# Four-branch layer: state-space, two convolution branches and attention, merged, projected, normalised

A Trainium2 kernel in Tile, and a series of changes to it. Each change is traced through the code, then its result is given.

The kernel handles 320 tokens (256 prompt tokens and 8 samples of 8) and streams weight units through the rotating buffers of `wpipe`, splitting each into a high and a low F32R part for three matmul passes per tile. The main loop in `run` issues these passes into `psm` banks, while generators such as `ssd_group`, `att_gen` and `cf_gen` are advanced between units and share the five `psb` banks through `take` and `give`. Short-lived [128, 320] tiles come from the 36-buffer `slots` pool, and phases A, D and B each have their own pool, which `done` closes before opening the next. Python-level keys in `self.R` order the code that is emitted, and Tile adds the semaphores and slot waits. At the end the squares of the output are summed per token on TensorE, a reciprocal root is spread over the partitions, and `self.h` is scaled and stored.

## The inputs

The reference program's inputs, by name, type and shape:

~~~text
x_prompt: float32 [1, 256, 2048]
x_sample: float32 [8, 8, 2048]
state_ssm: float32 [1, 8, 16, 64, 128]
state_conv_ssm: float32 [1, 8, 3, 2048]
state_conv_cf: float32 [1, 8, 30, 1024]
state_conv_sc: float32 [1, 8, 2, 1024]
cache_k: float32 [1, 8, 128, 4, 64]
cache_v: float32 [1, 8, 128, 4, 64]
norm_w: float32 [1, 2048]
w_in: float32 [1, 2048, 21008]
ssm_conv_w: float32 [1, 4, 2048]
ssm_conv_b: float32 [1, 2048]
ssm_dt_bias: float32 [1, 16]
ssm_a_log: float32 [1, 16]
ssm_d: float32 [1, 16]
ssm_norm_w: float32 [1, 1024]
w_out_ssm: float32 [1, 1024, 2048]
cf_conv_w: float32 [1, 31, 1024]
cf_conv_b: float32 [1, 1024]
cf_ln_w: float32 [1, 1024]
cf_ln_b: float32 [1, 1024]
w_out_cf: float32 [1, 1024, 2048]
sc_conv_w: float32 [1, 3, 1024]
w_out_sc: float32 [1, 1024, 2048]
att_sinks: float32 [1, 16]
w_out_att: float32 [1, 1024, 2048]
w_o: float32 [1, 2048, 2048]
final_norm_w: float32 [2048]
~~~

## The kernel

This version passes the check below. Parts that the changes do not touch are left out, as marked.

~~~python
from contextlib import ExitStack
import numpy as np
import concourse.bacc as bacc
import concourse.bass as bass
import concourse.tile as tile
from concourse import mybir
from concourse.bass_utils import run_bass_kernel_spmd
F32 = mybir.dt.float32
F32R = mybir.dt.float32r
AF = mybir.ActivationFunctionType
ALU = mybir.AluOpType
MUL, ADD, SUB, MAX, MIN = ALU.mult, ALU.add, ALU.subtract, ALU.max, ALU.min
PSUM = bass.MemoryType.PSUM
P = 128
T = 320
TP = 256
NB = 8
TS = 8
DM = 2048
UNIT = 1024
NEG = -1.0e30
ATT_BLOCKS = ((0, 0, 64), (64, 0, 128), (128, 0, 192), (192, 64, 256))
COL_Z, COL_XS, COL_B, COL_C, COL_DT = 0, 1024, 2048, 2560, 3072
COL_A, COL_GLU, COL_CFG = 3088, 4112, 5136
COL_GB, COL_GC, COL_SV, COL_SCG = 6160, 7184, 8208, 9232
COL_Q, COL_K, COL_V, COL_AG, COL_M = 10256, 11280, 11536, 11792, 12816
def pair_heads(j):
    kvp, rep = j // 4, j % 4
    return (2 * kvp) * 4 + rep, (2 * kvp + 1) * 4 + rep
def pair_perm(j):
    h0, h1 = pair_heads(j)
    return np.concatenate([np.arange(h0 * 64, h0 * 64 + 64), np.arange(h1 * 64, h1 * 64 + 64)])
ATT_PERM = np.concatenate([pair_perm(j) for j in range(8)])
def out_jobs(branch):
    seq = [("m", branch, 0)]
    for j in range(16):
        if j < 15:
            seq.append(("m", branch, j + 1))
        seq.append(("o", branch, j))
    return seq
# ... lines 41 to 59 left out
IN_COL = {"B": COL_B, "C": COL_C, "xs": COL_XS, "z": COL_Z, "k": COL_K, "v": COL_V, "gc": COL_GC, "sv": COL_SV,
          "gb": COL_GB, "scg": COL_SCG, "a": COL_A, "glu": COL_GLU, "cfg": COL_CFG}
BRANCH = {"A": 0, "B": 1, "C": 2, "D": 3}
def n_units(job):
    return 0 if job[0] == "dt" else (1 if job[0] == "o" else 2)
# ... lines 65 to 126 left out
def feat(v, n):
    return np.ascontiguousarray(v.reshape(n, P).T)
# ... lines 129 to 181 left out
OUTS = {
# ... lines 183 to 192 left out
class Builder:
    def __init__(self, nc, tc, ctx, ins, outs, layout):
        self.nc, self.tc, self.ctx, self.i, self.o, self.layout = nc, tc, ctx, ins, outs, layout
        self.cost = {"v": 0.0, "a": 0.0, "t": 0.0}
        self.R = {}
        self.gens = []
        self.banks = 5
        self.uid = 0
        self.busy = set()
        self.queue = []
    def pool(self, name, bufs=1, space=None):
        kw = {} if space is None else {"space": space}
        return self.tc.tile_pool(name=name, bufs=bufs, **kw)
    def nm(self, s):
        self.uid += 1
        return f"{s}_{self.uid}"
    def slot(self, nm="s", dt=F32):
        return self.ps_.tile([P, T], dt, tag="s", name=self.nm(nm))
    def bank(self, nm="b"):
        return self.pb_.tile([P, 512], F32, tag="b", name=self.nm(nm))
    def tile(self, pool, shape, tag, dt=F32, bufs=None):
        kw = {} if bufs is None else {"bufs": bufs}
        return pool.tile(shape, dt, tag=tag, name=self.nm(tag), **kw)
    @staticmethod
    def n(ap):
        r = 1
        for d in ap.shape[1:]:
            r *= d
        return r
    def vcost(self, out, *scalars):
        self.cost["v"] += self.n(out) / 0.96 + 69 + 60 * sum(not isinstance(x, (int, float)) for x in scalars)
    def vtt(self, out, a, b, op):
        self.vcost(out)
        self.nc.vector.tensor_tensor(out=out, in0=a, in1=b, op=op)
    def vts(self, out, a, s1, s2, op0, op1=None):
        self.vcost(out, s1)
        if op1 is None:
            self.nc.vector.tensor_scalar(out=out, in0=a, scalar1=s1, scalar2=None, op0=op0)
        else:
            self.nc.vector.tensor_scalar(out=out, in0=a, scalar1=s1, scalar2=s2, op0=op0, op1=op1)
    def vstt(self, out, a, s, b, op0, op1):
        self.vcost(out, s)
        self.nc.vector.scalar_tensor_tensor(out=out, in0=a, scalar=s, in1=b, op0=op0, op1=op1)
    def vcopy(self, out, a):
        self.vcost(out)
        self.nc.vector.tensor_copy(out=out, in_=a)
    def vrec(self, out, a):
        self.cost["v"] += self.n(out) * 8 / 0.96 + 69
        self.nc.vector.reciprocal(out=out, in_=a)
    def act(self, out, a, func, **kw):
        self.cost["a"] += self.n(out) / 1.2 + 92 + 93 * sum(not isinstance(v, (int, float)) for v in kw.values())
        self.nc.scalar.activation(out=out, in_=a, func=func, **kw)
    def acopy(self, out, a):
        self.cost["a"] += self.n(out) / 1.2 + 92
        self.nc.scalar.copy(out=out, in_=a)
    def ptt(self, out, a, b, op):
        self.nc.gpsimd.tensor_tensor(out=out, in0=a, in1=b, op=op)
    def pcopy(self, out, a):
        self.nc.gpsimd.tensor_copy(out=out, in_=a)
    def mm(self, out, lhsT, rhs, start=True, stop=True, share=1):
        n, m = self.n(rhs), self.n(lhsT)
        if lhsT.dtype == F32R:
            self.cost["t"] += max(n / 2.4, m / 1.2) + 3
        else:
            self.cost["t"] += 2 * max(n / 1.2, m / 1.2) / share + 5
        self.nc.tensor.matmul(out, lhsT=lhsT, rhs=rhs, start=start, stop=stop)
    def tr(self, out, in_):
        self.cost["t"] += 110
        k = in_.shape[0]
        self.nc.tensor.transpose(out, in_, self.C("ident")[0:k, 0:k])
    def store(self, out, in_):
        self.nc.gpsimd.dma_start(out=out, in_=in_)
    def C(self, name):
        key, o, w = self.layout[name]
        return self.ct[key][:, o:o + w]
    def take(self, k):
        while self.banks < k:
            yield None
        self.banks -= k
    def give(self, k):
        self.banks += k
    def wait(self, *keys):
        while not all(k in self.R for k in keys):
            yield None
    def lock(self, key):
        while key in self.busy:
            yield None
        self.busy.add(key)
    def unlock(self, key):
        self.busy.discard(key)
    def spawn(self, prio, name, gen):
        self.uid += 1
        self.gens.append((prio, self.uid, name, gen))
        self.gens.sort(key=lambda t: t[:2])
    def later(self, fn):
        self.queue.append(fn)
    def keep_warm(self, n):
        bk = self.bank("warm")
        for _ in range(n):
            self.nc.tensor.matmul(bk[:, 0:P], lhsT=self.ones, rhs=self.ones, start=True, stop=True)
    def token_sums(self, acc):
        bk = self.bank("sum")
        for c, t0 in enumerate((0, 128, 192)):
            self.mm(bk[:, c:c + 1], acc[:, t0:t0 + 128], self.ones[:, 0:1])
        return bk
    def rsqrt_cols(self, bk, scale, eps):
        ms, r, t = (self.tile(self.pc_, [P, 3], f"r{k}") for k in range(3))
        if isinstance(eps, float):
            self.vts(ms, bk[:, 0:3], scale, eps, MUL, ADD)
        else:
            self.vstt(ms, bk[:, 0:3], scale, eps, MUL, ADD)
        self.act(r, ms, AF.Sqrt)
        self.vrec(r, r)
        self.vstt(t, r, -0.5, r, MUL, MUL)
        self.vtt(t, t, ms, MUL)
        self.vstt(r, t, 1.5, r, ADD, MUL)
        return r
    def spread(self, cols):
        bk = self.bank("spr")
        ident = self.C("ident")
        for c, (t0, i0, n) in enumerate(((0, 0, 128), (128, 0, 128), (256, 64, 64))):
            self.mm(bk[:, t0:t0 + n], cols[:, c:c + 1].to_broadcast([P, P]), ident[:, i0:i0 + n])
        return bk
    def rms_gen(self, acc, scale, eps, dst):
        yield from self.take(1)
        bk = self.bank("sum")
        self.mm(bk[:, 0:T], self.ones, acc)
        yield None
        ms, t = self.slot("ms"), self.slot("nt")
        self.vts(ms, bk[:, 0:T], scale, eps, MUL, ADD)
        self.give(1)
        self.act(dst, ms, AF.Ln)
        self.act(dst, dst, AF.Exp, scale=-0.5)
        yield None
        self.vstt(t, dst, -0.5, dst, MUL, MUL)
        yield 0
        self.vtt(t, t, ms, MUL)
        yield 0
        self.vstt(dst, t, 1.5, dst, ADD, MUL)
    @staticmethod
    def b8(ap):
        return ap[:, TP:T].rearrange("p (b t) -> p b t", t=TS)
    @staticmethod
    def bt(ap, t):
        return ap.rearrange("p (b t) -> p b t", t=t)
    def silu_gate(self, g, sg):
        self.act(sg, g, AF.Sigmoid)
        self.ptt(g, g, sg, MUL)
    def dt_evac(self, ps):
        lo = self.slot("dtlo")[0:16]
        x = self.tile(self.pa_, [16, 384], "E", bufs=2)
        self.nc.gpsimd.memset(x[:, T:384], 0.0)
        self.acopy(lo, ps[32:48, 0:T])
        def rest():
            self.vtt(x[:, 0:T], ps[0:16, 0:T], lo, ADD)
            self.vtt(x[:, 0:T], x[:, 0:T], self.rs[0:16], MUL)
            self.give(1)
            self.R["dt_x"] = x
        self.later(rest)
    def dt_gen(self):
        pa, C = self.pa_, self.C
        yield from self.wait("dt_x")
        xr = self.R.pop("dt_x")
        yield from self.take(1)
        bk = self.bank("dtT")
        for c in range(3):
            self.tr(bk[:, 16 * c:16 * c + 16], xr[:, 128 * c:128 * c + 128])
        na = self.tile(pa, [P, 16], "na")
        self.act(na, C("a_log"), AF.Exp)
        yield None
        x, e, s, t, q = (self.tile(pa, [P, 3, 16], f"d{k}") for k in range(5))
        dt = self.tile(pa, [P, 3, 16], "dt")
        self.vtt(x, bk[:, 0:48].rearrange("p (c h) -> p c h", c=3), C("dt_bias").unsqueeze(1).to_broadcast([P, 3, 16]), ADD)
        self.give(1)
        yield 0
        self.vts(e, x, -1.0, None, MUL)
        yield 0
        self.vtt(e, e, x, MIN)
# ... lines 371 to 400 left out
        st = self.tile(pa, [P, 384], "E", bufs=2)
        self.nc.gpsimd.memset(st, 0.0)
        scs = self.tile(pa, [48, T], "scs", F32R)
        self.act(scs, C("scan")[0:48], AF.Copy, scale=0.0)
        self.id2 = self.tile(pa, [48, 16], "id2", F32R)
        self.acopy(self.id2, C("id2")[0:48])
        self.ones48 = self.tile(pa, [48, 64], "ones48", F32R)
# ... lines 408 to 441 left out
        tok = self.tile(pa, [P, 3, 96], "tok")
        e01 = self.tile(pa, [P, 2, 16], "e01")
        dl = self.tile(pa, [P, 16, NB], "dl")
        dte = self.tile(pa, [P, 3, 16], "dte")
# ... lines 446 to 451 left out
    def conv_raw(self, ci, ps):
        while self.raw == 4:
            self.advance({"v": 1e18}, only=("conv0", "conv1"))
        self.raw += 1
        cb = self.tile(self.pa_, [P, 347], "cb", bufs=4)
        self.nc.gpsimd.memset(cb[:, 0:3], 0.0)
        sv = self.bt(cb[:, 259:347], 11)
        self.pcopy(sv[:, :, 0:3], self.bt(self.C("conv_s")[:, ci * 24:ci * 24 + 24], 3))
        self.vtt(cb[:, 3:259], ps[:, 0:TP], self.rs[:, 0:TP], MUL)
        self.vtt(sv[:, :, 3:11], self.b8(ps), self.b8(self.rs), MUL)
        self.R["cb", ci] = cb
    def conv_lane(self, lane):
# ... lines 464 to 466 left out
        for ci in order[lane::2]:
# ... lines 468 to 472 left out
            acc = self.tile(self.pa_, [P, 347], "cv", bufs=4)
# ... lines 474 to 483 left out
            sg = self.tile(self.pa_, [P, 347], "cv", bufs=4)
            self.act(sg[:, 0:344], a, AF.Sigmoid)
            x = self.tile(self.pa_, [P, T], "cx", bufs=8)
            self.ptt(x[:, 0:TP], acc[:, 0:TP], sg[:, 0:TP], MUL)
            self.ptt(self.b8(x), c11(acc), c11(sg), MUL)
            self.R["cx", ci] = x
            self.raw -= 1
            yield 0
    def z_evac(self, ct, ps):
        z = self.slot("z")
        self.vtt(z, ps, self.rs, MUL)
        self.later(lambda: self.silu_gate(z, self.slot("zs")))
        self.R["z", ct] = z
    def ssd_group(self, g):
        pa, C = self.pa_, self.C
        Rk = ("cx", 8 + g), ("cx", 12 + g), ("cx", 2 * g), ("cx", 2 * g + 1)
        if g:
            yield from self.wait(("gdone", g - 1))
        h0 = self.tile(pa, [P, 2, NB, P], "h0")
        for q in range(2):
            self.nc.gpsimd.dma_start(out=h0[:, q].rearrange("p b c -> p (b c)"), in_=self.i["h0"][2 * g + q])
        yield from self.wait("cst", *Rk)
        Bt, Ct, x0, x1 = (self.R.pop(k) for k in Rk)
        xt = (x0, x1)
        cst, dt, dte, scs = (self.R[k] for k in ("cst", "dt", "dte", "scs"))
        hs = slice(4 * g, 4 * g + 4)
        sd = self.slot("sd", F32R)[0:48, 0:256]
        self.ptt(sd.rearrange("p (h l) -> p h l", h=4), scs[:, TP:T].bitcast(F32).unsqueeze(1).to_broadcast([48, 4, 64]),
                 self.id2[:, hs].bitcast(F32).unsqueeze(2).to_broadcast([48, 4, 64]), MUL)
        yield from self.take(4)
        b1, b2, b3, b4 = (self.bank(n) for n in ("xT", "xTs", "BT", "CB"))
        for c in range(2):
            for q in range(2):
# ... lines 517 to 521 left out
        self.tr(b3[:, 128:256], Bt[:, 128:256])
        self.mm(b3[0:64, 256:512], self.ones48, sd)
        self.mm(b4[:, 0:256], Bt[:, 0:128], Ct[:, 0:256])
        self.mm(b4[:, 256:384], Bt[:, 128:256], Ct[:, 128:256])
        self.mm(b4[0:64, 384:448], Bt[:, TP:T], Ct[:, TP:T])
        tokm = self.tile(pa, [64, 4, 64], "tokm")
        self.ptt(tokm, cst[0:64, 2, hs].unsqueeze(2).to_broadcast([64, 4, 64]),
                 C("negblk")[0:64].unsqueeze(1).to_broadcast([64, 4, 64]), ADD)
        self.R["pre", g] = d = dict(xt=xt, Ct=Ct, h0=h0)
        self.spawn(2, f"W{g}", self.ssd_w(g))
# ... lines 532 to 534 left out
        Es = self.tile(pa, [64, 4, 64], "Es")
# ... lines 536 to 538 left out
        CBs = self.tile(pa, [64, 64], "CBs")
        self.acopy(CBs, b4[0:64, 384:448])
        cb = self.tile(pa, [P, 3, P], "cbm")
        v3 = b4[:, 0:384].rearrange("p (c l) -> p c l", c=3)
        self.vtt(cb[:, 0:3:2], v3[:, 0:3:2], C("tri").unsqueeze(1).to_broadcast([P, 2, P]), MUL)
        self.acopy(cb[:, 1], v3[:, 1])
        d["cb"] = cb
        xf = self.tile(pa, [P, 2, 4, 64], "xf")
        self.vtt(xf, b1.rearrange("p (c h d) -> p c h d", c=2, h=4),
                 dt[:, 0:2, hs].unsqueeze(3).to_broadcast([P, 2, 4, 64]), MUL)
        xfs = self.tile(pa, [64, 4, 64], "xfs")
        self.vtt(xfs, h4(b2[0:64, 0:256]), dt[0:64, 2, hs].unsqueeze(2).to_broadcast([64, 4, 64]), MUL)
        d.update(xf=xf, xfs=xfs, Es=Es)
        BT = self.tile(pa, [P, 2, P], "BT")
        self.acopy(BT.rearrange("p c n -> p (c n)"), b3[:, 0:256])
        Bst = self.tile(pa, [96, 2, P], "Bst", F32R)
        for u in range(2):
            own = slice(32 * u, 32 * u + 32)
            self.acopy(Bst[own, u], b2[own, 256:384])
            self.acopy(Bst[64:96, u], b2[own, 256:384])
        yield None
        for u in range(2):
            own, other = slice(32 * u, 32 * u + 32), slice(32 - 32 * u, 64 - 32 * u)
            self.vtt(Bst[other, u], b2[own, 256:384], Bst[own, u].bitcast(F32), SUB)
        self.give(4)
        self.vtt(Es, Es, CBs.unsqueeze(1).to_broadcast([64, 4, 64]), MUL)
        d["ready"] = True
        xd = self.tile(pa, [P, 2, 4, 64], "xd")
        xds = self.slot("xds")[0:64, 0:256]
        for c in range(2):
            self.ptt(xd[:, c], xf[:, c], dte[:, c, hs].unsqueeze(2).to_broadcast([P, 4, 64]), MUL)
        self.ptt(h4(xds), xfs, dte[0:64, 2, hs].unsqueeze(2).to_broadcast([64, 4, 64]), MUL)
        yield None
        bm = self.tile(pa, [96, NB, P], "bm", F32R)
        for u in range(2):
            self.ptt(bm[:, 4 * u:4 * u + 4], Bst[:, u].bitcast(F32).unsqueeze(1).to_broadcast([96, 4, P]),
                     C("bmask")[0:96].unsqueeze(2).to_broadcast([96, 4, P]), MUL)
        xst = self.tile(pa, [96, 2, 256], "xst", F32R)
        for u in range(2):
            own, other = slice(32 * u, 32 * u + 32), slice(32 - 32 * u, 64 - 32 * u)
            self.acopy(xst[own, u], xds[own])
            self.acopy(xst[other, u], xds[own])
        yield None
        for u in range(2):
            own = slice(32 * u, 32 * u + 32)
            self.vtt(xst[64:96, u], xds[own], xst[own, u].bitcast(F32), SUB)
        yield from self.take(1)
        bp = self.bank("ps")
        for c in range(2):
            self.mm(bp[:, 0:256], BT[:, c], xd[:, c].rearrange("p h d -> p (h d)"), start=c == 0, stop=c == 1)
        yield None
        po = self.slot("po")[:, 0:256]
        self.acopy(po, bp[:, 0:256])
        self.store(self.o["p_ssm"][g], po)
        self.give(1)
        yield from self.wait(("W", g))
        dl = self.R["dl"]
        for q in range(2):
            for r in range(2):
                hv = h0[:, q, :, 64 * r:64 * r + 64]
                self.ptt(hv, hv, dl[:, 4 * g + 2 * q + r].unsqueeze(2).to_broadcast([P, NB, 64]), MUL)
        for bq in range(4):
            yield from self.take(1)
            bs = self.bank("hs")
            for k in range(2):
                b = 2 * bq + k
                self.mm(bs[:, k * 256:k * 256 + 256], bm[:, b], xst[:, b // 4])
            yield None
            v4 = bs.rearrange("p (b q c) -> p b q c", b=2, q=2)
            for q in range(2):
                hv = h0[:, q, 2 * bq:2 * bq + 2]
                self.vtt(hv, hv, v4[:, :, q], ADD)
            self.give(1)
            yield 0
        for q in range(2):
            self.store(self.o["s_ssm"][2 * g + q], h0[:, q].rearrange("p b c -> p (b c)"))
        yield from self.wait(("acc", 2 * g), ("acc", 2 * g + 1))
        self.R["gdone", g] = True
    def ssd_w(self, g):
        d, e01 = self.R["pre", g], self.R["e01"]
        Ct, h0 = d["Ct"], d["h0"]
        yield from self.take(1)
        bw = self.bank("W")
        for half in range(2):
            for b4 in range(4):
                off = TP + (8 * b4 if half == 0 else 8 * (4 + b4) - 24)
                self.mm(bw[32 * b4:32 * b4 + 32, 256 * half:256 * half + 256], Ct[:, off:off + 32],
                        h0[:, :, 4 * half + b4], share=4)
        self.R["W", g] = True
        yield None
        w = self.tile(self.pa_, [P, 4, 64], "Wsb")
        for k in range(4):
            self.act(w[:, k], bw[:, 64 * k:64 * k + 64], AF.Copy, scale=e01[:, 0, 4 * g + k:4 * g + k + 1])
        yield None
        for k in range(4):
            self.vstt(w[:, k], bw[:, 256 + 64 * k:320 + 64 * k], e01[:, 1, 4 * g + k:4 * g + k + 1], w[:, k], MUL, ADD)
        self.give(1)
        d["w"] = [w[:, 2 * q:2 * q + 2].rearrange("p k c -> p (k c)") for q in range(2)]
    def ssd_pair(self, ct):
        pa, C = self.pa_, self.C
        g, q = ct // 2, ct % 2
        d = self.R["pre", g]
        x = d["xt"][q]
        cst, scs = self.R["cst"], self.R["scs"]
        yield from self.take(1)
        bc = self.bank("cs")
        for r in range(2):
            h = 2 * ct + r
            self.mm(bc[:, 256 * r:256 * r + 256], self.id2[:, h:h + 1].to_broadcast([48, P]), scs[:, 0:TP])
        yield None
        while "ready" not in d or "w" not in d:
            yield None
        cb, xf, xfs, Es = d["cb"], d["xf"], d["xfs"], d["Es"]
        e = self.tile(pa, [P, 2, 3, P], "E", bufs=2)
        for r in range(2):
            h = 2 * ct + r
            o = 256 * r
            self.vts(e[:, r, 0], bc[:, o:o + 128], cst[:, 0, h:h + 1], 0.0, ADD, MIN)
            self.act(e[:, r, 1], bc[:, o + 128:o + 256], AF.Exp, bias=cst[:, 0, 32 + h:33 + h])
            self.vts(e[:, r, 2], bc[:, o + 128:o + 256], cst[:, 1, h:h + 1], 0.0, ADD, MIN)
            yield 0
        self.act(e[:, :, 0:3:2], e[:, :, 0:3:2], AF.Exp)
        self.give(1)
        yield None
        ef = e.rearrange("p r c l -> p r (c l)")
        self.vtt(ef, ef, cb.rearrange("p c l -> p (c l)").unsqueeze(1).to_broadcast([P, 2, 384]), MUL)
        yield None
        yield from self.take(1)
        by = self.bank("y")
        o = (slice(0, 64), slice(64, 128))
        for r in range(2):
            self.mm(by[o[r], 0:256], xf[:, 0, 2 * q + r], e[:, r, 0:2].rearrange("p c l -> p (c l)"), stop=False, share=2)
        for r in range(2):
            self.mm(by[o[r], 128:256], xf[:, 1, 2 * q + r], e[:, r, 2], start=False, share=2)
        for r in range(2):
            self.mm(by[o[r], TP:T], xfs[:, 2 * q + r], Es[:, 2 * q + r], share=2)
        self.tr(by[:, T:T + 128], d["w"][q])
        yield None
        y = self.slot("y")
        self.vstt(y, x, C("d_skip")[:, ct:ct + 1], by[:, 0:T], MUL, ADD)
        for u in range(2):
            yb = self.b8(y)[:, 4 * u:4 * u + 4]
            self.vtt(yb, yb, self.bt(by[:, T:T + 128], 32)[:, :, 24 * u:24 * u + 8], ADD)
        self.give(1)
        self.cx += 2
        self.R["acc", ct] = True
# ... lines 685 to 694 left out
    def a_final(self):
        yield from self.wait(*[("y", ct) for ct in range(8)])
        rsA = self.slot("rsA")
        yield from self.rms_gen(self.R.pop("ssq"), 1.0 / 1024, 1e-5, rsA)
        w = self.C("ssm_nw")
        ys = [self.R.pop(("y", ct)) for ct in range(8)]
        def scale(ct):
            self.vstt(ys[ct], ys[ct], w[:, ct:ct + 1], rsA, MUL, MUL)
        self.R["act", "A"] = yield from self.wave(8, [scale], lambda ct: ys[ct])
        yield from self.wait(*[("gdone", g) for g in range(4)])
        self.store(self.o["conv"], self.stg)
    def wave(self, n, stages, src):
        hl = [None] * n
        def hi(i):
            hl[i] = (self.slot("uh", F32R), self.slot("ul", F32R))
            self.acopy(hl[i][0], src(i))
        def lo(i):
            self.vtt(hl[i][1], src(i), hl[i][0].bitcast(F32), SUB)
# ... lines 713 to 719 left out
    def q_evac(self, j, ps):
        self.vtt(self.qo[:, j, 0:TP], ps[:, 0:TP], self.rs[:, 0:TP], MUL)
        dst = self.qs[:, j // 4].rearrange("p (b j t) -> p b j t", b=NB, j=4)[:, :, j % 4]
        self.vtt(dst, self.b8(ps), self.b8(self.rs), MUL)
        self.R["q", j] = True
    def att_gen(self):
# ... lines 726 to 728 left out
        self.ct["c3"] = pd.tile([P, self.i["c3"].shape[1]], F32, tag="c3", name="c3")
# ... lines 730 to 735 left out
        vt = self.tile(pd, [P, 2, 256], "vt")
        vs = self.tile(pd, [64, 256], "vs")
        self.sm = [self.tile(pd, [P, 704], f"p{k}") for k in range(2)]
# ... lines 739 to 766 left out
    def att_split(self):
        yield from self.wait(("gated", "D"), ("outdone", "C"))
        self.R["act", "D"] = yield from self.wave(8, [], lambda j: self.qo[:, j])
    def att_lane(self, kvp):
        pd = self.pd_
        kc = self.tile(pd, [P, NB, P], "kc")
        vc = self.tile(pd, [P, NB, P], "vc")
# ... lines 774 to 782 left out
    def softmax(self, s, blocks, sinks, banks):
        pd = self.pd_
        nb = len(blocks)
        m, d, e = (self.tile(pd, [P, 4], f"sm{k}", bufs=2) for k in range(3))
# ... lines 787 to 810 left out
    def att_prompt(self, j, kvp):
# ... lines 812 to 834 left out
        pT = self.tile(pd, [P, 6, 128], "pT", bufs=2)
# ... lines 836 to 848 left out
    def att_sample(self, kvp, half, kc, vc):
# ... lines 850 to 872 left out
        pT = self.tile(pd, [P, 6, 128], "pT", bufs=2)
# ... lines 874 to 891 left out
    def sc_gen(self):
        yield from self.wait("poolC")
        self.ct["c4"] = self.hp.tile([P, self.i["c4"].shape[1]], F32, tag="c4", name="c4")
# ... lines 895 to 908 left out
    def sc_tile(self, i, hl):
        C = self.C
        cb = self.tile(self.hp, [P, 338], "scb", bufs=2)
# ... lines 912 to 918 left out
        acc = self.tile(self.hp, [P, 338], "sca", bufs=2)
# ... lines 920 to 945 left out
    def glu_evac(self, i, ps):
        g = self.slot("glu")
        self.vtt(g, ps, self.rs, MUL)
        def rest():
            self.act(g, g, AF.Sigmoid)
            self.R["glu", i] = g
        self.later(rest)
    def cf_gen(self):
        C = self.C
        yield from self.wait("poolB", "c4")
        pbp = self.pbp_
        us = self.tile(pbp, [P, 8, T], "us")
        tot = self.tile(pbp, [P, T], "tot")
        w, bb = C("cf_w"), C("cf_b")
        for i in range(8):
            yield from self.wait(("a", i), ("glu", i))
            cb = self.tile(pbp, [P, 590], "cfb", bufs=3)
            cfs = self.tile(pbp, [P, 240], "cfs", bufs=2)
# ... lines 964 to 990 left out
        mu = self.tile(pbp, [P, T], "mu")
# ... lines 992 to 994 left out
        var = self.tile(pbp, [P, T], "tot")
        for i in range(9):
# ... lines 997 to 1000 left out
            elif i > 1:
                sq = self.tile(pbp, [P, T], "bsg", bufs=4)
# ... lines 1003 to 1006 left out
        rsB = self.tile(pbp, [P, T], "mu")
# ... lines 1008 to 1012 left out
        def s0(i):
            self.vstt(us[:, i], us[:, i], lw[:, i:i + 1], rsB, MUL, MUL)
            sg = self.tile(pbp, [P, T], "bsg", bufs=4)
            self.act(sg, gs[i], AF.Sigmoid)
            self.ptt(gs[i], gs[i], sg, MUL)
        def s1(i):
            sgs[i] = self.tile(pbp, [P, T], "bsg", bufs=4)
            self.act(sgs[i], us[:, i], AF.Sigmoid, bias=lb[:, i:i + 1])
        def s2(i):
            self.vstt(us[:, i], us[:, i], lb[:, i:i + 1], sgs[i], ADD, MUL)
        def s3(i):
            self.vtt(gs[i], us[:, i], gs[i], MUL)
        self.R["act", "B"] = yield from self.wave(8, [s0, s1, s2, s3], lambda i: gs[i])
    def merge_evac(self, br, j, ps):
        g = self.slot("mg")
        self.vtt(g, ps, self.rs, MUL)
        self.later(lambda: self.act(g, g, AF.Sigmoid))
        self.R["mg", br, j] = g
    def out_evac(self, br, j, ps):
# ... lines 1032 to 1042 left out
        hi = self.hhp.tile([P, T], F32R, tag=f"hh{j}", name=f"hh{j}")
# ... lines 1044 to 1046 left out
        def rest():
            self.acopy(hi, h)
            self.later(lambda: self.vtt(lo, h, hi.bitcast(F32), SUB))
# ... lines 1050 to 1054 left out
    def wo_load(self, j):
        xr = self.slot("xr")
        self.nc.gpsimd.dma_start(out=xr, in_=self.i["x"][:, j])
        self.R["xr", j] = xr
# ... lines 1059 to 1065 left out
        def rest():
            for a, b in zip(cuts, cuts[1:]):
                self.act(sq[:, a:b], y[:, a:b], AF.Square)
            if j == 0:
                self.R["ysq"] = sq
            elif j == 14:
                self.vtt(self.R["ysq"], self.R["ysq"], sq, ADD)
            elif j < 15:
                self.later(lambda: self.vtt(self.R["ysq"], self.R["ysq"], sq, ADD))
            else:
                self.R["ysq2"] = sq
            self.act(y, y, AF.Copy, scale=self.C("fin_w")[:, j:j + 1])
# ... lines 1078 to 1107 left out
    def done(self, name):
        ec = self.ctx.enter_context
        def swap(old, key, attr):
            if old:
                self.stacks.pop(old).close()
            st = ExitStack()
            self.stacks[key] = st
            setattr(self, attr, st.enter_context(self.pool("phase" + key)))
        if name == "af":
            self.stacks.pop("A").close()
            self.hp = ec(self.pool("hacc"))
            self.h = self.hp.tile([P, 16, T], F32, tag="h", name="h")
            swap(None, "D", "pd_")
            self.R["poolD"] = self.R["poolC"] = True
        elif name == "D":
            swap("D", "B", "pbp_")
            self.R["poolB"] = True
        elif name == "B":
            self.stacks.pop("B").close()
            self.hhp = ec(self.pool("hh"))
    def advance(self, limits, only=None):
        blocked = set()
        while True:
            live = [t for t in self.gens if t[2] not in blocked and (only is None or t[2] in only)]
            if not live:
                return
# ... lines 1134 to 1144 left out
    def load(self, idx):
        t = self.pw.tile([P, UNIT], F32, tag="w", bufs=4, name=f"w{idx}")
        self.nc.sync.dma_start(out=t, in_=self.i["wu"][idx])
        self.w[idx] = t
    def split_hi(self, idx):
        hi = self.pw.tile([P, 8, P], F32R, tag="wh", bufs=4, name=f"wh{idx}")
        self.acopy(hi, self.w[idx].rearrange("p (k m) -> p k m", k=8))
        self.hl[idx] = hi
    def split_lo(self, idx):
        hi = self.hl[idx]
        lo = self.pw.tile([P, 8, P], F32R, tag="wl", bufs=3, name=f"wl{idx}")
        self.vtt(lo, self.w.pop(idx).rearrange("p (k m) -> p k m", k=8), hi.bitcast(F32), SUB)
        self.hl[idx] = (hi, lo)
    def passes(self, acc, idx, s, last, act, ks=range(8)):
        nc = self.nc
        hi, lo = self.hl[idx]
        for k in ks:
            kk = 8 * s + k
            rh, rl = act[kk]
            nc.tensor.matmul(acc, lhsT=hi[:, k], rhs=rh, start=kk == 0, stop=False)
            nc.tensor.matmul(acc, lhsT=hi[:, k], rhs=rl, start=False, stop=False)
            nc.tensor.matmul(acc, lhsT=lo[:, k], rhs=rh, start=False, stop=last and k == 7)
    def run(self):
        nc, ctx, i = self.nc, self.ctx, self.i
        ec = ctx.enter_context
        self.pc_ = pc = ec(self.pool("consts"))
        self.pw = ec(self.pool("wpipe"))
        self.px = ec(self.pool("xs"))
        self.ps_ = ec(self.pool("slots", bufs=36))
        self.pp = ec(self.pool("psm", bufs=3, space=PSUM))
        self.pb_ = ec(self.pool("psb", bufs=5, space=PSUM))
        ec(self.tc.manual_schedule())
        self.w, self.hl, self.ct, self.stacks = {}, {}, {}, {}
        self.cx = 8
        self.ctiles = 0
        self.raw = 0
        stream = []
        for job in job_list():
            nu = n_units(job)
            for s in range(nu):
                stream.append((job, s, s == nu - 1))
        N = len(stream)
        self.ones = pc.tile([P, P], F32, tag="ones", name="ones")
        nc.vector.memset(self.ones, 1.0)
        for key in ("c1", "c2"):
            self.ct[key] = pc.tile([P, i[key].shape[1]], F32, tag=key, name=key)
        self.rs = pc.tile([P, T], F32, tag="rs", name="rs")
        xh = self.px.tile([P, 16, T], F32R, tag="xh", name="xh")
        xl = self.px.tile([P, 16, T], F32R, tag="xl", name="xl")
        self.qo = self.px.tile([P, 8, T], F32, tag="qo", name="qo")
        self.qs = self.px.tile([P, 2, 256], F32, tag="qs", name="qs")
        self.stg = self.px.tile([P, 16, 27], F32, tag="stg", name="stg")
        self.scst = self.px.tile([P, 8, 18], F32, tag="scst", name="scst")
        xact = [(xh[:, k], xl[:, k]) for k in range(16)]
        xstack = ExitStack()
        xp = xstack.enter_context(self.pool("xload"))
        xin = xp.tile([P, 16, T], F32, tag="xin", name="xin")
        wdt = xp.tile([P, 256], F32, tag="wdt", name="wdt")
        dtw = xp.tile([P, 16, 48], F32R, tag="dtw", name="dtw")
        nc.scalar.dma_start(out=self.ct["c1"], in_=i["c1"])
        def load_x(a, b):
            nc.sync.dma_start(out=xin[:, a:b], in_=i["x"][:, a:b])
        def load_half(h):
            n = h // 2
            if n not in self.w:
                self.w[n] = self.pw.tile([P, UNIT], F32, tag="w", bufs=4, name=f"w{n}")
            c = slice(512 * (h % 2), 512 * (h % 2) + 512)
            nc.sync.dma_start(out=self.w[n][:, c], in_=i["wu"][n][:, c])
        halves = 0
        for a, b in ((0, 1), (1, 2), (2, 3), (3, 4), (4, 6), (6, 8), (8, 10), (10, 12), (12, 14), (14, 16)):
            load_x(a, b)
            while 4 * halves <= 3 * b - 1 and halves < 8:
                load_half(halves)
                halves += 1
        nc.scalar.preload_act_table(AF.Sigmoid)
        self.keep_warm(8)
        nw = self.C("norm_w")
        w3 = wdt.rearrange("p (k m) -> p k m", k=16)
        self.banks -= 2
        dps = self.bank("dt")
        acc = [self.pp.tile([P, T], F32, tag="m", name=f"acc_{n}") for n in range(2)] + [self.bank("acc")[:, 0:T]]
        sums = [None, None]
        def half(h):
            n = h // 2
            if n not in self.hl:
                self.hl[n] = (self.pw.tile([P, 8, P], F32R, tag="wh", bufs=4, name=f"wh{n}"),
                              self.pw.tile([P, 8, P], F32R, tag="wl", bufs=3, name=f"wl{n}"))
            hi, lo = self.hl[n]
            k = slice(4 * (h % 2), 4 * (h % 2) + 4)
            src = self.w[n].rearrange("p (k m) -> p k m", k=8)[:, k]
            self.acopy(hi[:, k], src)
            self.vtt(lo[:, k], src, hi[:, k].bitcast(F32), SUB)
            if h % 2:
                self.w.pop(n)
        done = 0
        for k in range(16):
            self.act(xh[:, k], xin[:, k], AF.Copy, scale=nw[:, k:k + 1])
            self.vstt(xl[:, k], xin[:, k], nw[:, k:k + 1], xh[:, k].bitcast(F32), MUL, SUB)
            while 4 * done <= 3 * k + 2:
                half(done)
                done += 1
                if halves < 12:
                    load_half(halves)
                    halves += 1
            sq = self.slot("xsq")
            if k % 2 == 0:
                self.ptt(sq, xin[:, k], xin[:, k], MUL)
            else:
                self.act(sq, xin[:, k], AF.Square)
            if k < 2:
# ... lines 1255 to 1284 left out
        def dt_passes(k):
            if k < 15:
                nc.tensor.matmul(dps[0:48, 0:T], lhsT=dtw[:, k], rhs=xh[:, k], start=k == 0, stop=False)
            nc.tensor.matmul(dps[0:16, 0:T], lhsT=dtw[:, k, 0:16], rhs=xl[:, k], start=False, stop=False)
            if k == 15:
                nc.tensor.matmul(dps[0:48, 0:T], lhsT=dtw[:, k], rhs=xh[:, k], start=False, stop=True)
# ... lines 1291 to 1302 left out
        for n in range(3):
            self.evac(stream[2 * n][0], acc[n])
        self.give(1)
        pend.append((("dt", 0), dps))
        self.R["rs"] = True
        self.spawn(1, "dt", self.dt_gen())
        for lane in range(2):
# ... lines 1310 to 1319 left out
        for idx in range(6, N):
# ... lines 1321 to 1346 left out
            elif job[0] == "wo":
                act = self.R["act", "H"]
                if s == 0:
                    if job[1] == 0:
                        nc.scalar.preload_act_table(AF.Sqrt)
                        self.wo_load(0)
                    if job[1] < 15:
                        self.wo_load(job[1] + 1)
            else:
                act = xact
            if s == 0:
                cur = self.pp.tile([P, T], F32, tag="m", name=f"acc{idx}")
            if idx < N - 1:
                self.passes(cur, idx, s, last, act)
            else:
                self.passes(cur, idx, s, False, act, range(4))
                ms0 = self.tile(pc, [P, 3], "ms0")
                self.vts(ms0, self.token_sums(self.R["ysq"])[:, 0:3], 1.0 / DM, 1e-6, MUL, ADD)
                self.passes(cur, idx, s, True, act, range(4, 8))
            if last:
                pend.append((job, cur))
            if job[0] == "o" and job[2] == 15:
                self.R.pop(("act", job[1]))
            lim = {k: base[k] + slot_ns - carry[k] for k in carry}
            self.advance({**lim, "t": self.cost["t"] + 1200})
            spent = self.cost["t"] - base["t"]
            for k in carry:
                carry[k] = max(0.0, self.cost[k] - lim[k] - spent)
        for p in pend:
            self.evac(*p)
        while self.queue:
            queue, self.queue = self.queue, []
            for fn in queue:
                fn()
        ysum = self.token_sums(self.R["ysq2"])
        self.keep_warm(6)
        r = self.rsqrt_cols(ysum, 1.0 / DM, ms0)
        bk = self.spread(r)[:, 0:T]
        j = 0
        for n in (1, 1, 1, 2, 2, 3, 3, 3):
            for c in range(j, j + n):
                self.vtt(self.h[:, c], self.h[:, c], bk, MUL)
            nc.sync.dma_start(out=self.o["y"][:, j:j + n], in_=self.h[:, j:j + n])
            j += n
def assemble(r):
    f = np.float32
    y = r["y"].transpose(2, 1, 0).reshape(T, DM)
    yp, ys = y[:TP].reshape(1, TP, DM), y[TP:].reshape(NB, TS, DM)
    p_ssm = r["p_ssm"].reshape(4, P, 4, 64).transpose(0, 2, 3, 1).reshape(1, 1, 16, 64, P)
    s_ssm = r["s_ssm"].reshape(8, P, NB, 2, 64).transpose(2, 0, 3, 4, 1).reshape(1, NB, 16, 64, P)
    def conv(a, k):
        n = a.shape[1]
        a = a.transpose(2, 1, 0).reshape(9 * k, n * P)
        return a[:k].reshape(1, 1, k, n * P), a[k:].reshape(1, NB, k, n * P)
    p_c, s_c = conv(r["conv"], 3)
    p_f, s_f = conv(r["cf"], 30)
    p_s, s_s = conv(r["sc"], 2)
    kv = r["kv"].transpose(2, 1, 0)
    res = {}
    for n, s, old in (("k", 0, r["kold"]), ("v", 2, r["vold"])):
        t = kv[:, s:s + 2].reshape(T, 256)
        res["p" + n] = t[128:256].reshape(1, 1, P, 4, 64)
        res["s" + n] = np.concatenate([old, t[TP:].reshape(NB, TS, 256)], 1).reshape(1, NB, P, 4, 64)
    outs = (yp, ys, p_ssm, p_c, p_f, p_s, res["pk"], res["pv"], s_ssm, s_c, s_f, s_s, res["sk"], res["sv"])
    return tuple(np.ascontiguousarray(a) for a in outs)
def kernel(**inputs):
    arrays, layout = prep(inputs)
    nc = bacc.Bacc("TRN2", target_bir_lowering=False, num_devices=1)
    ins = {k: nc.dram_tensor("in_" + k, v.shape, F32, kind="ExternalInput").ap() for k, v in arrays.items()}
    outs = {k: nc.dram_tensor("out_" + k, s, F32, kind="ExternalOutput").ap() for k, s in OUTS.items()}
    with tile.TileContext(nc) as tc, ExitStack() as ctx:
        Builder(nc, tc, ctx, ins, outs, layout).run()
    r = run_bass_kernel_spmd(nc, [{"in_" + k: v for k, v in arrays.items()}], core_ids=[0])
    got = {k: r.results[0]["out_" + k] for k in OUTS}
    return assemble(got)
~~~

## The check

Each version is built for the chip and then run in the instruction-level simulator with its race detector on. The run must end, and the outputs must be finite and agree with the reference within bounds. A version can fail by a data race (a PSUM bank conflict among them), a semaphore race, a deadlock, NaN or inf, wrong values, a read of memory that it has not written, or a refusal by the build. The simulator fills memory that was never written with NaN and refuses most reads of bytes that still belong to an earlier tile. Tile gives a tile its slot at its first write; tiles of one tag take their slots in the order in which the code first writes them, while other ready work may be reordered; a deadlock over slots is found when the kernel is built.

## Change 1, to the kernel above

~~~diff
--- before.py
+++ after.py
@@ -290,18 +290,15 @@
         bk = self.bank("warm")
         for _ in range(n):
             self.nc.tensor.matmul(bk[:, 0:P], lhsT=self.ones, rhs=self.ones, start=True, stop=True)
-    def token_sums(self, acc):
-        bk = self.bank("sum")
+    def token_sums(self, acc, bk=None, start=True, stop=True):
+        bk = bk or self.bank("sum")
         for c, t0 in enumerate((0, 128, 192)):
-            self.mm(bk[:, c:c + 1], acc[:, t0:t0 + 128], self.ones[:, 0:1])
+            self.mm(bk[:, c:c + 1], acc[:, t0:t0 + 128], self.ones[:, 0:1], start=start and c == 0, stop=stop and c == 2)
         return bk
     def rsqrt_cols(self, bk, scale, eps):
         ms, r, t = (self.tile(self.pc_, [P, 3], f"r{k}") for k in range(3))
-        if isinstance(eps, float):
-            self.vts(ms, bk[:, 0:3], scale, eps, MUL, ADD)
-        else:
-            self.vstt(ms, bk[:, 0:3], scale, eps, MUL, ADD)
-        self.act(r, ms, AF.Sqrt)
+        self.act(r, bk[:, 0:3], AF.Sqrt, scale=scale, bias=self.eps)
+        self.vts(ms, bk[:, 0:3], scale, eps, MUL, ADD)
         self.vrec(r, r)
         self.vstt(t, r, -0.5, r, MUL, MUL)
         self.vtt(t, t, ms, MUL)
@@ -563,7 +560,7 @@
         self.give(4)
         self.vtt(Es, Es, CBs.unsqueeze(1).to_broadcast([64, 4, 64]), MUL)
         d["ready"] = True
-        xd = self.tile(pa, [P, 2, 4, 64], "xd")
+        xd = self.tile(self.pe_, [P, 2, 4, 64], "xd", bufs=1)
         xds = self.slot("xds")[0:64, 0:256]
         for c in range(2):
             self.ptt(xd[:, c], xf[:, c], dte[:, c, hs].unsqueeze(2).to_broadcast([P, 4, 64]), MUL)
@@ -582,15 +579,12 @@
         for u in range(2):
             own = slice(32 * u, 32 * u + 32)
             self.vtt(xst[64:96, u], xds[own], xst[own, u].bitcast(F32), SUB)
-        yield from self.take(1)
-        bp = self.bank("ps")
-        for c in range(2):
-            self.mm(bp[:, 0:256], BT[:, c], xd[:, c].rearrange("p h d -> p (h d)"), start=c == 0, stop=c == 1)
-        yield None
-        po = self.slot("po")[:, 0:256]
-        self.acopy(po, bp[:, 0:256])
-        self.store(self.o["p_ssm"][g], po)
-        self.give(1)
+        self.R["end", g] = BT, xd
+        if g < 3:
+            yield from self.take(1)
+            self.end_state(g)
+            yield None
+            self.give(1)
         yield from self.wait(("W", g))
         dl = self.R["dl"]
         for q in range(2):
@@ -614,6 +608,14 @@
             self.store(self.o["s_ssm"][2 * g + q], h0[:, q].rearrange("p b c -> p (b c)"))
         yield from self.wait(("acc", 2 * g), ("acc", 2 * g + 1))
         self.R["gdone", g] = True
+    def end_state(self, g):
+        BT, xd = self.R.pop(("end", g))
+        bp = self.bank("ps")
+        for c in range(2):
+            self.mm(bp[:, 0:256], BT[:, c], xd[:, c].rearrange("p h d -> p (h d)"), start=c == 0, stop=c == 1)
+        po = self.slot("po")[:, 0:256]
+        self.acopy(po, bp[:, 0:256])
+        self.store(self.o["p_ssm"][g], po)
     def ssd_w(self, g):
         d, e01 = self.R["pre", g], self.R["e01"]
         Ct, h0 = d["Ct"], d["h0"]
@@ -1170,6 +1172,7 @@
         self.pc_ = pc = ec(self.pool("consts"))
         self.pw = ec(self.pool("wpipe"))
         self.px = ec(self.pool("xs"))
+        self.pe_ = ec(self.pool("ends"))
         self.ps_ = ec(self.pool("slots", bufs=36))
         self.pp = ec(self.pool("psm", bufs=3, space=PSUM))
         self.pb_ = ec(self.pool("psb", bufs=5, space=PSUM))
@@ -1186,6 +1189,8 @@
         N = len(stream)
         self.ones = pc.tile([P, P], F32, tag="ones", name="ones")
         nc.vector.memset(self.ones, 1.0)
+        self.eps = pc.tile([P, 1], F32, tag="eps", name="eps")
+        nc.vector.memset(self.eps, 1e-6)
         for key in ("c1", "c2"):
             self.ct[key] = pc.tile([P, i[key].shape[1]], F32, tag=key, name=key)
         self.rs = pc.tile([P, T], F32, tag="rs", name="rs")
@@ -1360,8 +1365,7 @@
                 self.passes(cur, idx, s, last, act)
             else:
                 self.passes(cur, idx, s, False, act, range(4))
-                ms0 = self.tile(pc, [P, 3], "ms0")
-                self.vts(ms0, self.token_sums(self.R["ysq"])[:, 0:3], 1.0 / DM, 1e-6, MUL, ADD)
+                ysum = self.token_sums(self.R["ysq"], stop=False)
                 self.passes(cur, idx, s, True, act, range(4, 8))
             if last:
                 pend.append((job, cur))
@@ -1378,15 +1382,15 @@
             queue, self.queue = self.queue, []
             for fn in queue:
                 fn()
-        ysum = self.token_sums(self.R["ysq2"])
-        self.keep_warm(6)
-        r = self.rsqrt_cols(ysum, 1.0 / DM, ms0)
+        self.token_sums(self.R["ysq2"], ysum, start=False)
+        r = self.rsqrt_cols(ysum, 1.0 / DM, 1e-6)
+        self.end_state(3)
         bk = self.spread(r)[:, 0:T]
         j = 0
-        for n in (1, 1, 1, 2, 2, 3, 3, 3):
-            for c in range(j, j + n):
-                self.vtt(self.h[:, c], self.h[:, c], bk, MUL)
-            nc.sync.dma_start(out=self.o["y"][:, j:j + n], in_=self.h[:, j:j + n])
+        for n in (1, 1, 2, 2, 3, 3, 2, 1, 1):
+            hj = self.h[:, j:j + n]
+            self.vtt(hj, hj, bk.unsqueeze(1).to_broadcast([P, n, T]), MUL)
+            nc.sync.dma_start(out=self.o["y"][:, j:j + n], in_=hj)
             j += n
 def assemble(r):
     f = np.float32
~~~

The change moves group 3's `p_ssm` matmuls into an `end_state(3)` call at the kernel's end, puts `xd` in a new pool `pe_`, and sums `ysq` and `ysq2` in one bank. Two things are to be checked: whether group 3's `BT` still owns its bytes when `end_state(3)` reads it, and whether `token_sums` overwrites, then accumulates, each column of `ysum`.

`BT = self.tile(pa, [P, 2, P], "BT")` stays in the phase-A pool; only `xd` moves to `pe_`. Group 3 skips `end_state` under `if g < 3:` and still sets `("gdone", 3)`, so `a_final` can end. `done("af")` then runs `self.stacks.pop("A").close()` and opens `hacc` and `phaseD`, later `phaseB` and `hh`, over the freed bytes. Group 3's `BT` still has a reader to come, so a tile laid over it cannot be written before the matmuls of `end_state(3)`.

In `token_sums` the start flag on column 0 clears the bank's bits and the second call adds, so the sums are well formed. But `ysum` and `bp` are both tiles of tag `b`, and `bp` is written later in the code, so its first write follows that of `ysum`.

The circle closes: `ysum` reads `self.R["ysq"]`, squares of `wo` results; those need `self.R["act", "H"]`, copied from `h`; `h` and tiles that it is computed from live in the pools opened over A; the first write over `BT`'s bytes waits for `BT`'s release; the release waits for `bp`'s matmuls; these wait for `ysum`.

Verdict: it deadlocks.

Result: the version deadlocked.

~~~text
DeadlockException: Deadlock detected!
  line 1421, in kernel: with tile.TileContext(nc) as tc, ExitStack() as ctx:
~~~

## Change 2, to the kernel above

~~~diff
--- before.py
+++ after.py
@@ -290,18 +290,15 @@
         bk = self.bank("warm")
         for _ in range(n):
             self.nc.tensor.matmul(bk[:, 0:P], lhsT=self.ones, rhs=self.ones, start=True, stop=True)
-    def token_sums(self, acc):
-        bk = self.bank("sum")
+    def token_sums(self, acc, bk=None, start=True, stop=True):
+        bk = bk or self.bank("sum")
         for c, t0 in enumerate((0, 128, 192)):
-            self.mm(bk[:, c:c + 1], acc[:, t0:t0 + 128], self.ones[:, 0:1])
+            self.mm(bk[:, c:c + 1], acc[:, t0:t0 + 128], self.ones[:, 0:1], start=start and c == 0, stop=stop and c == 2)
         return bk
     def rsqrt_cols(self, bk, scale, eps):
         ms, r, t = (self.tile(self.pc_, [P, 3], f"r{k}") for k in range(3))
-        if isinstance(eps, float):
-            self.vts(ms, bk[:, 0:3], scale, eps, MUL, ADD)
-        else:
-            self.vstt(ms, bk[:, 0:3], scale, eps, MUL, ADD)
-        self.act(r, ms, AF.Sqrt)
+        self.act(r, bk[:, 0:3], AF.Sqrt, scale=scale, bias=self.eps)
+        self.vts(ms, bk[:, 0:3], scale, eps, MUL, ADD)
         self.vrec(r, r)
         self.vstt(t, r, -0.5, r, MUL, MUL)
         self.vtt(t, t, ms, MUL)
@@ -549,7 +546,7 @@
         xfs = self.tile(pa, [64, 4, 64], "xfs")
         self.vtt(xfs, h4(b2[0:64, 0:256]), dt[0:64, 2, hs].unsqueeze(2).to_broadcast([64, 4, 64]), MUL)
         d.update(xf=xf, xfs=xfs, Es=Es)
-        BT = self.tile(pa, [P, 2, P], "BT")
+        BT = self.tile(self.pe_, [P, 2, P], "BT", bufs=1)
         self.acopy(BT.rearrange("p c n -> p (c n)"), b3[:, 0:256])
         Bst = self.tile(pa, [96, 2, P], "Bst", F32R)
         for u in range(2):
@@ -563,7 +560,7 @@
         self.give(4)
         self.vtt(Es, Es, CBs.unsqueeze(1).to_broadcast([64, 4, 64]), MUL)
         d["ready"] = True
-        xd = self.tile(pa, [P, 2, 4, 64], "xd")
+        xd = self.tile(self.pe_, [P, 2, 4, 64], "xd", bufs=1)
         xds = self.slot("xds")[0:64, 0:256]
         for c in range(2):
             self.ptt(xd[:, c], xf[:, c], dte[:, c, hs].unsqueeze(2).to_broadcast([P, 4, 64]), MUL)
@@ -582,15 +579,12 @@
         for u in range(2):
             own = slice(32 * u, 32 * u + 32)
             self.vtt(xst[64:96, u], xds[own], xst[own, u].bitcast(F32), SUB)
-        yield from self.take(1)
-        bp = self.bank("ps")
-        for c in range(2):
-            self.mm(bp[:, 0:256], BT[:, c], xd[:, c].rearrange("p h d -> p (h d)"), start=c == 0, stop=c == 1)
-        yield None
-        po = self.slot("po")[:, 0:256]
-        self.acopy(po, bp[:, 0:256])
-        self.store(self.o["p_ssm"][g], po)
-        self.give(1)
+        self.R["end", g] = BT, xd
+        if g < 3:
+            yield from self.take(1)
+            self.end_state(g)
+            yield None
+            self.give(1)
         yield from self.wait(("W", g))
         dl = self.R["dl"]
         for q in range(2):
@@ -614,6 +608,14 @@
             self.store(self.o["s_ssm"][2 * g + q], h0[:, q].rearrange("p b c -> p (b c)"))
         yield from self.wait(("acc", 2 * g), ("acc", 2 * g + 1))
         self.R["gdone", g] = True
+    def end_state(self, g):
+        BT, xd = self.R.pop(("end", g))
+        bp = self.bank("ps")
+        for c in range(2):
+            self.mm(bp[:, 0:256], BT[:, c], xd[:, c].rearrange("p h d -> p (h d)"), start=c == 0, stop=c == 1)
+        po = self.slot("po")[:, 0:256]
+        self.acopy(po, bp[:, 0:256])
+        self.R["po", g] = po
     def ssd_w(self, g):
         d, e01 = self.R["pre", g], self.R["e01"]
         Ct, h0 = d["Ct"], d["h0"]
@@ -1170,6 +1172,7 @@
         self.pc_ = pc = ec(self.pool("consts"))
         self.pw = ec(self.pool("wpipe"))
         self.px = ec(self.pool("xs"))
+        self.pe_ = ec(self.pool("ends"))
         self.ps_ = ec(self.pool("slots", bufs=36))
         self.pp = ec(self.pool("psm", bufs=3, space=PSUM))
         self.pb_ = ec(self.pool("psb", bufs=5, space=PSUM))
@@ -1186,6 +1189,8 @@
         N = len(stream)
         self.ones = pc.tile([P, P], F32, tag="ones", name="ones")
         nc.vector.memset(self.ones, 1.0)
+        self.eps = pc.tile([P, 1], F32, tag="eps", name="eps")
+        nc.vector.memset(self.eps, 1e-6)
         for key in ("c1", "c2"):
             self.ct[key] = pc.tile([P, i[key].shape[1]], F32, tag=key, name=key)
         self.rs = pc.tile([P, T], F32, tag="rs", name="rs")
@@ -1360,8 +1365,7 @@
                 self.passes(cur, idx, s, last, act)
             else:
                 self.passes(cur, idx, s, False, act, range(4))
-                ms0 = self.tile(pc, [P, 3], "ms0")
-                self.vts(ms0, self.token_sums(self.R["ysq"])[:, 0:3], 1.0 / DM, 1e-6, MUL, ADD)
+                ysum = self.token_sums(self.R["ysq"], stop=False)
                 self.passes(cur, idx, s, True, act, range(4, 8))
             if last:
                 pend.append((job, cur))
@@ -1378,15 +1382,15 @@
             queue, self.queue = self.queue, []
             for fn in queue:
                 fn()
-        ysum = self.token_sums(self.R["ysq2"])
-        self.keep_warm(6)
-        r = self.rsqrt_cols(ysum, 1.0 / DM, ms0)
+        self.token_sums(self.R["ysq2"], ysum, start=False)
+        self.end_state(3)
+        r = self.rsqrt_cols(ysum, 1.0 / DM, 1e-6)
         bk = self.spread(r)[:, 0:T]
         j = 0
-        for n in (1, 1, 1, 2, 2, 3, 3, 3):
-            for c in range(j, j + n):
-                self.vtt(self.h[:, c], self.h[:, c], bk, MUL)
-            nc.sync.dma_start(out=self.o["y"][:, j:j + n], in_=self.h[:, j:j + n])
+        for n in (1, 1, 2, 2, 3, 3, 2, 1, 1):
+            hj = self.h[:, j:j + n]
+            self.vtt(hj, hj, bk.unsqueeze(1).to_broadcast([P, n, T]), MUL)
+            nc.sync.dma_start(out=self.o["y"][:, j:j + n], in_=hj)
             j += n
 def assemble(r):
     f = np.float32
~~~

The change moves the `p_ssm` matmuls into `end_state`, called late for group 3, keeps `BT` and `xd` in pool `pe_`, and accumulates both token sums in one bank. Two things are to be checked: whether each column of `ysum` holds `ysq` plus `ysq2` under the new start flags, and whether each group's `po` reaches `self.o["p_ssm"]`.

The call `self.token_sums(self.R["ysq"], stop=False)` issues three matmuls, with the start flag only at `c == 0`. Its output spans 128 partitions, so by the Trainium skill's page "PSUM — Partial Sum Buffer" it clears the written-bits of the whole 2 KiB bank in all four quadrants; columns 1 and 2 then overwrite. The second call passes `ysum` and `start=False`, finds all three columns' bits set and adds. Each column holds `ysq` plus `ysq2`.

For `p_ssm`, the diff deletes `self.store(self.o["p_ssm"][g], po)` from `ssd_group`. In its place `end_state` runs two matmuls into `bp`, copies them with `self.acopy(po, bp[:, 0:256])` and ends with `self.R["po", g] = po`. That line only files a Python handle under a key new in this diff; it emits no DMA, and no added line takes the key out again.

`end_state` runs for g = 0, 1, 2 and 3, and all four times `po` stays in SBUF. The four [128, 256] blocks of `p_ssm` are never written in DRAM and keep the simulator's NaN fill.

Verdict: it produces NaN or inf.

Result: the version produced NaN or inf.

~~~text
output 0 (1, 256, 2048): relative error 8.498e-07 (under 2e-2 is asked for); farthest at (0, 177, 1039): 0.7924948930740356 for 0.792502760887146
output 1 (8, 8, 2048): relative error 1.066e-06 (under 2e-2 is asked for); farthest at (0, 5, 498): -1.2714290618896484 for -1.2714215517044067
output 2 (1, 1, 16, 64, 128): relative error nan (under 2e-2 is asked for); farthest at (0, 0, 0, 0, 0): nan for 0.0028965058736503124; 131072 of 131072 elements are not finite
output 3 (1, 1, 3, 2048): relative error 4.375e-07 (under 2e-2 is asked for); farthest at (0, 0, 0, 479): 2.8838274478912354 for 2.883829355239868
output 4 (1, 1, 30, 1024): relative error 5.280e-07 (under 2e-2 is asked for); farthest at (0, 0, 15, 122): -1.123998761177063 for -1.1239961385726929
[cut]
~~~

## Change 3, to the kernel above

~~~diff
--- before.py
+++ after.py
@@ -290,18 +290,15 @@
         bk = self.bank("warm")
         for _ in range(n):
             self.nc.tensor.matmul(bk[:, 0:P], lhsT=self.ones, rhs=self.ones, start=True, stop=True)
-    def token_sums(self, acc):
-        bk = self.bank("sum")
+    def token_sums(self, acc, bk=None, start=True, stop=True):
+        bk = bk or self.bank("sum")
         for c, t0 in enumerate((0, 128, 192)):
-            self.mm(bk[:, c:c + 1], acc[:, t0:t0 + 128], self.ones[:, 0:1])
+            self.mm(bk[:, c:c + 1], acc[:, t0:t0 + 128], self.ones[:, 0:1], start=start and c == 0, stop=stop and c == 2)
         return bk
     def rsqrt_cols(self, bk, scale, eps):
         ms, r, t = (self.tile(self.pc_, [P, 3], f"r{k}") for k in range(3))
-        if isinstance(eps, float):
-            self.vts(ms, bk[:, 0:3], scale, eps, MUL, ADD)
-        else:
-            self.vstt(ms, bk[:, 0:3], scale, eps, MUL, ADD)
-        self.act(r, ms, AF.Sqrt)
+        self.act(r, bk[:, 0:3], AF.Sqrt, scale=scale, bias=self.eps)
+        self.vts(ms, bk[:, 0:3], scale, eps, MUL, ADD)
         self.vrec(r, r)
         self.vstt(t, r, -0.5, r, MUL, MUL)
         self.vtt(t, t, ms, MUL)
@@ -549,7 +546,7 @@
         xfs = self.tile(pa, [64, 4, 64], "xfs")
         self.vtt(xfs, h4(b2[0:64, 0:256]), dt[0:64, 2, hs].unsqueeze(2).to_broadcast([64, 4, 64]), MUL)
         d.update(xf=xf, xfs=xfs, Es=Es)
-        BT = self.tile(pa, [P, 2, P], "BT")
+        BT = self.tile(self.pe_, [P, 2, P], "BT", bufs=1)
         self.acopy(BT.rearrange("p c n -> p (c n)"), b3[:, 0:256])
         Bst = self.tile(pa, [96, 2, P], "Bst", F32R)
         for u in range(2):
@@ -563,7 +560,7 @@
         self.give(4)
         self.vtt(Es, Es, CBs.unsqueeze(1).to_broadcast([64, 4, 64]), MUL)
         d["ready"] = True
-        xd = self.tile(pa, [P, 2, 4, 64], "xd")
+        xd = self.tile(self.pe_, [P, 2, 4, 64], "xd", bufs=1)
         xds = self.slot("xds")[0:64, 0:256]
         for c in range(2):
             self.ptt(xd[:, c], xf[:, c], dte[:, c, hs].unsqueeze(2).to_broadcast([P, 4, 64]), MUL)
@@ -582,15 +579,12 @@
         for u in range(2):
             own = slice(32 * u, 32 * u + 32)
             self.vtt(xst[64:96, u], xds[own], xst[own, u].bitcast(F32), SUB)
-        yield from self.take(1)
-        bp = self.bank("ps")
-        for c in range(2):
-            self.mm(bp[:, 0:256], BT[:, c], xd[:, c].rearrange("p h d -> p (h d)"), start=c == 0, stop=c == 1)
-        yield None
-        po = self.slot("po")[:, 0:256]
-        self.acopy(po, bp[:, 0:256])
-        self.store(self.o["p_ssm"][g], po)
-        self.give(1)
+        self.R["end", g] = BT, xd
+        if g < 3:
+            yield from self.take(1)
+            self.end_state(g)
+            yield None
+            self.give(1)
         yield from self.wait(("W", g))
         dl = self.R["dl"]
         for q in range(2):
@@ -614,6 +608,14 @@
             self.store(self.o["s_ssm"][2 * g + q], h0[:, q].rearrange("p b c -> p (b c)"))
         yield from self.wait(("acc", 2 * g), ("acc", 2 * g + 1))
         self.R["gdone", g] = True
+    def end_state(self, g):
+        BT, xd = self.R.pop(("end", g))
+        bp = self.bank("ps")
+        for c in range(2):
+            self.mm(bp[:, 0:256], BT[:, c], xd[:, c].rearrange("p h d -> p (h d)"), start=c == 0, stop=c == 1)
+        po = self.slot("po")[:, 0:256]
+        self.acopy(po, bp[:, 0:256])
+        self.store(self.o["p_ssm"][g], po)
     def ssd_w(self, g):
         d, e01 = self.R["pre", g], self.R["e01"]
         Ct, h0 = d["Ct"], d["h0"]
@@ -1170,6 +1172,7 @@
         self.pc_ = pc = ec(self.pool("consts"))
         self.pw = ec(self.pool("wpipe"))
         self.px = ec(self.pool("xs"))
+        self.pe_ = ec(self.pool("ends"))
         self.ps_ = ec(self.pool("slots", bufs=36))
         self.pp = ec(self.pool("psm", bufs=3, space=PSUM))
         self.pb_ = ec(self.pool("psb", bufs=5, space=PSUM))
@@ -1186,6 +1189,8 @@
         N = len(stream)
         self.ones = pc.tile([P, P], F32, tag="ones", name="ones")
         nc.vector.memset(self.ones, 1.0)
+        self.eps = pc.tile([P, 1], F32, tag="eps", name="eps")
+        nc.vector.memset(self.eps, 1e-6)
         for key in ("c1", "c2"):
             self.ct[key] = pc.tile([P, i[key].shape[1]], F32, tag=key, name=key)
         self.rs = pc.tile([P, T], F32, tag="rs", name="rs")
@@ -1360,8 +1365,7 @@
                 self.passes(cur, idx, s, last, act)
             else:
                 self.passes(cur, idx, s, False, act, range(4))
-                ms0 = self.tile(pc, [P, 3], "ms0")
-                self.vts(ms0, self.token_sums(self.R["ysq"])[:, 0:3], 1.0 / DM, 1e-6, MUL, ADD)
+                ysum = self.token_sums(self.R["ysq"], stop=False)
                 self.passes(cur, idx, s, True, act, range(4, 8))
             if last:
                 pend.append((job, cur))
@@ -1378,15 +1382,15 @@
             queue, self.queue = self.queue, []
             for fn in queue:
                 fn()
-        ysum = self.token_sums(self.R["ysq2"])
-        self.keep_warm(6)
-        r = self.rsqrt_cols(ysum, 1.0 / DM, ms0)
+        self.token_sums(self.R["ysq2"], ysum, start=False)
+        self.end_state(3)
+        r = self.rsqrt_cols(ysum, 1.0 / DM, 1e-6)
         bk = self.spread(r)[:, 0:T]
         j = 0
-        for n in (1, 1, 1, 2, 2, 3, 3, 3):
-            for c in range(j, j + n):
-                self.vtt(self.h[:, c], self.h[:, c], bk, MUL)
-            nc.sync.dma_start(out=self.o["y"][:, j:j + n], in_=self.h[:, j:j + n])
+        for n in (1, 1, 2, 2, 3, 3, 2, 1, 1):
+            hj = self.h[:, j:j + n]
+            self.vtt(hj, hj, bk.unsqueeze(1).to_broadcast([P, n, T]), MUL)
+            nc.sync.dma_start(out=self.o["y"][:, j:j + n], in_=hj)
             j += n
 def assemble(r):
     f = np.float32
~~~

The change moves the `p_ssm` work into `end_state`, called last for group 3, keeps `BT` and `xd` in single buffers of `pe_`, and accumulates both token sums in `ysum`. Two things are to be checked: whether group 3's `BT` and `xd` stay intact until `end_state(3)` reads them, and whether each column of `ysum` starts fresh and then accumulates under the new flags.

`pe_` is entered through `ec` and stays open for the whole run, so closing phase A does not touch `BT` or `xd`. Each tag has one buffer and four writers, g = 0 to 3. For g = 0, 1, 2 the matmuls of `end_state(g)` are emitted before `self.R["gdone", g] = True`, and group g + 1 waits for that key, so the old tile's last read precedes the new tile's write and the buffer passes on three times. After group 3 no group follows, and both tiles are intact for `end_state(3)`. The four calls make four stores to `p_ssm`.

`ysum` gets its start flag only at `c == 0` of the first call. The Trainium skill's page "PSUM — Partial Sum Buffer" says this clears the bank's bits on every quadrant written, here all four; columns 1 and 2 overwrite, and the `start=False` call then adds to all three. The `passes` in between write `cur`, a `psm` bank. The final chunks, 1+1+2+2+3+3+2+1+1, cover all 16 rows of `self.h`.

Verdict: it passes the check.

Result: the version passed the check.

## Change 4, to the kernel above

~~~diff
--- before.py
+++ after.py
@@ -290,10 +290,10 @@
         bk = self.bank("warm")
         for _ in range(n):
             self.nc.tensor.matmul(bk[:, 0:P], lhsT=self.ones, rhs=self.ones, start=True, stop=True)
-    def token_sums(self, acc):
-        bk = self.bank("sum")
+    def token_sums(self, acc, bk=None, start=True, stop=True):
+        bk = bk or self.bank("sum")
         for c, t0 in enumerate((0, 128, 192)):
-            self.mm(bk[:, c:c + 1], acc[:, t0:t0 + 128], self.ones[:, 0:1])
+            self.mm(bk[:, c:c + 1], acc[:, t0:t0 + 128], self.ones[:, 0:1], start=start and c == 0, stop=stop and c == 2)
         return bk
     def rsqrt_cols(self, bk, scale, eps):
         ms, r, t = (self.tile(self.pc_, [P, 3], f"r{k}") for k in range(3))
~~~

The change gives `token_sums` optional `bk`, `start` and `stop` arguments, and sets the start flag only on its first column's matmul and the stop flag only on its last. Two things are to be checked: whether columns 1 and 2 of the bank are overwritten rather than added to stale data, and whether the existing callers get a separate, complete sum from the defaults.

`self.bank("sum")` is a [128, 512] F32 tile, one full 2 KiB PSUM bank. The stationary operand `acc[:, t0:t0 + 128]` has 128 columns, so each matmul writes one fp32 column on all 128 partitions, four quadrants. With the defaults, `start and c == 0` is true for column 0 alone. The Trainium skill's page "PSUM — Partial Sum Buffer" states that such a matmul clears the written-bits of the whole bank in the quadrants it writes. The three matmuls write one bank of one tile, so they stay in code order, and TensorE matmuls complete in program order; columns 1 and 2 therefore find their bits clear and overwrite whatever the bank held. The stop flag on `c == 2` alone changes no data.

The printed callers are `self.token_sums(self.R["ysq"])[:, 0:3]` and `self.token_sums(self.R["ysq2"])`. Both leave `bk` at `None`, so `bk or self.bank("sum")` takes a new bank tile each time, and both leave `start` and `stop` at `True`. Each call therefore opens with its own clearing matmul and writes three columns once. A call in a line left out was written for the old signature, passes `acc` alone and gets the same defaults. `ms0` receives the first sum, and `rsqrt_cols` adds it to the second as its `eps`.

Verdict: it passes the check.

Result: the version passed the check.

## Change 5, on top of change 3

~~~diff
--- before.py
+++ after.py
@@ -580,7 +580,7 @@
             own = slice(32 * u, 32 * u + 32)
             self.vtt(xst[64:96, u], xds[own], xst[own, u].bitcast(F32), SUB)
         self.R["end", g] = BT, xd
-        if g < 3:
+        if g < 2:
             yield from self.take(1)
             self.end_state(g)
             yield None
~~~

The change lowers the bound in `ssd_group` from `g < 3` to `g < 2`, so that only groups 0 and 1 call `end_state` there. Two things are to be checked: whether group 3's `BT` and `xd` can take the single `pe_` buffers after group 2's tiles, and whether every group's `self.o["p_ssm"][g]` is stored by some call of `end_state`.

`BT` and `xd` have one buffer each in `pe_`. In group 2 `BT` is written by `self.acopy(BT.rearrange("p c n -> p (c n)"), b3[:, 0:256])` and `xd` by two `ptt` calls; their reader is the matmul pair in `end_state`. With `if g < 2:` that pair is not emitted for group 2, so both tiles have their last access in those writes and are released after them. Group 3 starts behind `("gdone", 2)` and takes both buffers once those writes are done, with no read to wait for; `end_state(3)` reads its own data.

The store `self.store(self.o["p_ssm"][g], po)` stands inside `end_state`. In the version it starts from, the calls are `self.end_state(g)` under the bound and `self.end_state(3)` after the loop. The new bound admits g = 0 and 1, and the tail adds 3. The entry `("end", 2)` is put in `self.R` and never handed to a call.

Three stores serve four blocks. Block 2 of `p_ssm`, heads 8 to 11 after `assemble`, is never written and keeps the simulator's NaN fill.

Verdict: it produces NaN or inf.

Result: the version produced NaN or inf.

~~~text
output 0 (1, 256, 2048): relative error 8.498e-07 (under 2e-2 is asked for); farthest at (0, 177, 1039): 0.7924948930740356 for 0.792502760887146
output 1 (8, 8, 2048): relative error 1.066e-06 (under 2e-2 is asked for); farthest at (0, 5, 498): -1.2714290618896484 for -1.2714215517044067
output 2 (1, 1, 16, 64, 128): relative error nan (under 2e-2 is asked for); farthest at (0, 0, 8, 0, 0): nan for 0.001962109236046672; 32768 of 131072 elements are not finite
output 3 (1, 1, 3, 2048): relative error 4.375e-07 (under 2e-2 is asked for); farthest at (0, 0, 0, 479): 2.8838274478912354 for 2.883829355239868
output 4 (1, 1, 30, 1024): relative error 5.280e-07 (under 2e-2 is asked for); farthest at (0, 0, 15, 122): -1.123998761177063 for -1.1239961385726929
[cut]
~~~
